# A change to a kernel

A Trainium2 kernel in raw Bass. Each change is traced through the code before it is run; then its result is given, and at the end why.

## The inputs

From the reference program:

~~~python
D_MODEL = 1024
BATCH = 1
SEQ = 512
DEPTH = 1
HG_HEADS = 4
HG_DIM = 128
HG_WIDTH = HG_HEADS * HG_DIM
CHUNK = 64
ATT_Q_HEADS = 8
ATT_KV_HEADS = 2
ATT_HEAD_DIM = 64
ATT_GROUP = ATT_Q_HEADS // ATT_KV_HEADS
ATT_WIDTH = ATT_Q_HEADS * ATT_HEAD_DIM
KV_WIDTH = ATT_KV_HEADS * ATT_HEAD_DIM
WINDOW = 128
BLOCK = 128
NUM_BUCKETS = 32
MAX_DISTANCE = 128
D_FF = 2816
N_MOD = 9
EPS = 1e-6
MIX_WIDTH = HG_WIDTH + ATT_WIDTH
IN_SPLITS = (HG_WIDTH, HG_WIDTH, HG_WIDTH, HG_WIDTH, HG_WIDTH, ATT_WIDTH, KV_WIDTH, KV_WIDTH)
D_IN = sum(IN_SPLITS)
kernel_name = "hybrid_hgrn2_swa_macaron_encoder"
_drawn_inputs = setup_inputs
def setup_inputs(seed: int = 0) -> dict:
    key = jax.random.key(seed)
    ks = jax.random.split(key, 16)
    L, D, F = DEPTH, D_MODEL, D_FF
    nrm = jax.random.normal
    return {
        "x": nrm(ks[0], (BATCH, SEQ, D), jnp.float32),
        "c": nrm(ks[1], (BATCH, D), jnp.float32),
        "w_ada": nrm(ks[2], (L, D, N_MOD * D), jnp.float32) * 0.02,
        "b_ada": nrm(ks[3], (L, N_MOD * D), jnp.float32) * 0.02,
        "norm_g": 1.0 + 0.02 * nrm(ks[4], (L, 3, D), jnp.float32),
        "w_ffn1_in": nrm(ks[5], (L, D, 2 * F), jnp.float32) * D ** -0.5,
        "w_ffn1_out": nrm(ks[6], (L, F, D), jnp.float32) * F ** -0.5,
        "w_ffn2_in": nrm(ks[7], (L, D, 2 * F), jnp.float32) * D ** -0.5,
        "w_ffn2_out": nrm(ks[8], (L, F, D), jnp.float32) * F ** -0.5,
        "w_mix_in": nrm(ks[9], (L, D, D_IN), jnp.float32) * D ** -0.5,
        "w_mix_out": nrm(ks[10], (L, MIX_WIDTH, D), jnp.float32) * MIX_WIDTH ** -0.5,
        "hgrn_lb": nrm(ks[11], (2, L + 1, HG_WIDTH), jnp.float32),
        "hgrn_norm_g": 1.0 + 0.02 * nrm(ks[12], (L, HG_WIDTH), jnp.float32),
        "qk_norm_g": 1.0 + 0.02 * nrm(ks[13], (L, 2, ATT_HEAD_DIM), jnp.float32),
        "attn_sink": 0.5 * nrm(ks[14], (L, ATT_Q_HEADS), jnp.float32),
        "rel_bias": 0.5 * nrm(ks[15], (NUM_BUCKETS, ATT_Q_HEADS), jnp.float32),
    }
def setup_inputs(seed=0):
    import zlib
    import numpy as np
    out = dict(_drawn_inputs(seed))
    spreads = {}
    factors = {'b_ada': 2.725,
     'norm_g': 7.524,
     'hgrn_lb': 4.606,
     'hgrn_norm_g': 8.0,
     'qk_norm_g': 8.0,
     'attn_sink': 8.0,
     'rel_bias': 4.103}
    for name, (base, spread) in spreads.items():
        noise = np.random.default_rng([zlib.crc32(name.encode()), seed]).standard_normal(out[name].shape)
        drawn = base * np.exp(spread * noise) if base else spread * noise
        out[name] = __import__('jax').numpy.asarray(drawn.astype(out[name].dtype))
    for name, factor in factors.items():
        out[name] = (out[name] * factor).astype(out[name].dtype)
    return out
~~~

## The kernel

This version passes the check below. Parts that the changes do not touch are left out, as marked.

~~~python
import math
from contextlib import ExitStack
import concourse.bass as bass
import numpy as np
from concourse import mybir
P = 128
TOK = 512
D = 1024
DT = D // P
TT = TOK // P
FF = 2816
FT = FF // P
FPAIRS = FT // 2
HH = 4
QH, KVH, DH = 8, 2, 64
GRP = QH // KVH
AW = QH * DH
HW_ = HH * P
D_IN = 5 * HW_ + AW + 2 * KVH * DH
WIN = 128
NB, MAXD = 32, 128
EPS = 1e-6
NEG = -1e30
ROW = 512
# ... lines 25 to 37 left out
R_QKG = 116
Z_FF, Z_FB, Z_Q, Z_AQ, Z_AK, Z_AV, Z_I, Z_G = 0, 4, 8, 12, 16, 17, 18, 22
LEVELS = 8
def bucket_table():
    table = np.zeros((NB + 1, ROW), np.float32)
    for i in range(ROW):
# ... lines 44 to 47 left out
        half = NB // 2
# ... lines 49 to 66 left out
def build(nc, x, c, w_ada, b_ada, norm_g, w_ffn1_in, w_ffn1_out, w_ffn2_in, w_ffn2_out,
# ... lines 68 to 72 left out
    AX = mybir.AxisListType
# ... lines 74 to 80 left out
    def at(name, shape, dt, offset):
        return nc.alloc_sbuf_tensor_at(name, shape, dt, offset=offset)
    def take(nbytes):
        here = top[0]
        top[0] += (nbytes + 63) // 64 * 64
        return here
    KB = 1024
# ... lines 88 to 94 left out
    O_RAW0, O_RAW1 = take(8 * KB), take(8 * KB)
# ... lines 96 to 101 left out
    ada_acc = at("ada_acc", [P, D], f32, o_ada + 16 * KB)
# ... lines 103 to 106 left out
    ident = at("ident", [P, P], f32, take(512))
    ones = at("ones", [P, P], f32, take(512))
    masks = at("masks", [P, LEVELS, P], mybir.dt.uint8, take(1024))
    vec = at("vec", [P, P], f32, take(512))
    modv = at("modv", [P, 9 * DT], f32, take(288))
    cact = at("cact", [P, DT], f32, take(32))
    fac = at("fac", [P, 3, DT], f32, take(96))
    gates = at("gates", [P, 3, DT], f32, take(96))
    eps_t = at("eps_t", [P, 1], f32, take(4))
    ind_qk = at("ind_qk", [P, 18], f32, take(72))
    lb_t = at("lb_t", [P, 8, 8], f32, take(256))
    lbv, omlb = lb_t[:, 6, :], lb_t[:, 7, :]
    sink_r = at("sink_r", [1, QH], f32, take(32))
# ... lines 120 to 125 stand in the diff
    rms0 = at("rms0", [P, 3, TT], f32, take(48))
    wbias = at("wbias", [P, 2, 2], f32, take(16))
    wb0 = at("wb0", [P, 4], f32, take(16))
    sel_b = at("sel_b", [10, 2, P], f32r, take(1024))
    region = take(0)
    region += (o_hi - region) % 2048
    x_nat = at("x_nat", [P, TT, D], f32, region + 64 * KB)
    scale_in = [at(f"scale_in{i}", [P, DT, 2 * P], f32, o) for i, o in enumerate((o_hi, o_lo + 8 * KB))]
    scale_half = [at(f"scale_half{i}", [P, 4, TOK], f32, o) for i, o in enumerate((o_hi + 8 * KB, o_ada))]
# ... lines 135 to 140 stand in the diff
    xn = at("xn", [P, TT, D], f32, region + 48 * KB)
    table = at("table", [NB + 1, ROW], f32, o_ada + 16 * KB)
    rows = at("rows", [P, P], f32, region + 82 * KB + 512)
    c_row = at("c_row", [DT, P], f32, region + 82 * KB)
    row8 = at("row8", [QH, ROW], f32, region + 80 * KB)
# ... lines 146 to 185 left out
    with ctx:
        bank = [ctx.enter_context(nc.psum_tensor(f"bank{i}", [P, TOK], f32)) for i in range(8)]
        def sem(name):
            return ctx.enter_context(nc.semaphore(name))
# ... lines 190 to 197 left out
        whi_done, wlo_done, stage_done = sem("whi_done"), sem("wlo_done"), sem("stage_done")
        consts_loaded, c_loaded, c_step = sem("consts_loaded"), sem("c_loaded"), sem("c_step")
        bias_consts = sem("bias_consts")
        rows_loaded = sem("rows_loaded")
        masks_loaded = sem("masks_loaded")
        x_loaded = [sem("x_loaded0"), sem("x_loaded1")]
# ... lines 204 to 210 stand in the diff
        first_split, first_used = sem("first_split"), sem("first_used")
        s_step, s_mm, shift_out = sem("s_step"), sem("s_mm"), sem("shift_out")
        p0_raw, wb_step, wb_sum, wb_done = (sem(n) for n in ("p0_raw", "wb_step", "wb_sum", "wb_done"))
        bias_mm, rowpad_done = sem("bias_mm"), sem("rowpad_done")
        bias_stored, rows_stored = sem("bias_stored"), sem("rows_stored")
        bias_loaded = [sem("bias_loaded0"), sem("bias_loaded1")]
        sink_step = sem("sink_step")
        lb_dve, lb_exp, qg_done = sem("lb_dve"), sem("lb_exp"), sem("qg_done")
# ... lines 219 to 221 left out
        class Norm:
            def __init__(self, r):
# ... lines 224 to 228 left out
                self.rt = sem(f"n{r}_rt")
                self.rinv, self.t = sem(f"n{r}_rinv"), sem(f"n{r}_t")
                self.hi, self.lo = sem(f"n{r}_hi"), sem(f"n{r}_lo")
                if r:
                    self.sq, self.ss = sem(f"n{r}_sq"), sem(f"n{r}_ss")
                    self.acc, self.bc = sem(f"n{r}_acc"), sem(f"n{r}_bc")
# ... lines 235 to 240 left out
        norms = [Norm(r) for r in range(3)]
        x_upd = [sem(f"x_upd{r}") for r in range(3)]
        fac_done = [sem(f"fac_done{r}") for r in range(3)]
# ... lines 244 to 304 left out
        XN_BANK = (4, 5, 6, 4, 5, 6, 4, 5)
        block = ctx.enter_context(nc.Block())
        @block.sync
        def _(sp):
            wa = w_ada[0].rearrange("(k p) m -> p k m", p=P)
            def load_scale(q, piece):
                sp.dma_start(scale_in[q][:, 4 * piece:4 * piece + 4, :],
                             wa[:, 4 * piece:4 * piece + 4, D + 2 * P * q:D + 2 * P * (q + 1)]
                             ).then_inc(first_ready[2 * q + piece], 16)
            def load_scale_half(piece):
                sp.dma_start(scale_half[piece][:], wa[:, 4 * piece:4 * piece + 4, D + TOK:2 * D]
                             ).then_inc(first_ready[4 + piece], 16)
            def load_shift(half, piece):
                sp.dma_start(shift_in[half][piece][:], wa[:, 4 * piece:4 * piece + 4, half * TOK:(half + 1) * TOK]
                             ).then_inc(first_ready[2 * half + piece], 16)
            def load_ada(v, kk):
                sp.wait_ge(acc_step, 8 * v + 2 * (kk - 1))
                sp.dma_start(ada[kk % 2][:], wa[:, 2 * kk:2 * kk + 2, bass.ds(v * D, D)]
                             ).then_inc(ada_ready[kk % 2], 16)
            def load_w(n, tiles, ready):
                dst = (w_first[n] if n < 2 else raw[n % 2])[:].rearrange("p (k m) -> p k m", k=DT)
                col = n % 2 * FF + n // 2 * 2 * P
                sp.dma_start(dst[:, tiles, :], ffns[0].w_in[:, tiles, col:col + 2 * P]).then_inc(ready, 16)
# ... lines 328 to 339 stand in the diff
            load_scale(1, 1)
            load_w(1, everything, raw_ready[1])
            load_scale_half(0)
            load_scale_half(1)
            sp.wait_ge(whi_done, 1)
            load_w(2, everything, raw_ready[0])
# ... lines 346 to 356 stand in the diff
            def load_ffn(f, with_ada):
                def load_in(i, u):
                    if f.r and isinstance(i, int) and (i, u) == (1, 0):
                        sp.wait_ge(norms[f.r].wacc, 1)
                    slot_free(f.n0 + 2 * i + u)
                    sp.dma_start(raw[u][:].rearrange("p (k m) -> p k m", k=DT),
                                 f.w_in[:, :, bass.ds(u * FF + i * (2 * P), 2 * P)]).then_inc(raw_ready[u], 16)
# ... lines 364 to 366 left out
                if with_ada:
                    sp.wait_ge(shift_out, 2)
# ... lines 369 to 404 left out
            sp.dma_start(masks[:], masks_c.ap()).then_inc(masks_loaded, 16)
            wmi = w_mix_in[0].rearrange("(k p) m -> p k m", p=P)
            wq = wmi[:, :, 5 * HW_:5 * HW_ + AW].rearrange("p k (g j d) -> p k g j d", g=KVH, j=GRP)
            for m in range(M_MIXIN):
                n = N_MIXIN + m
                if m == 2:
                    sp.wait_ge(norms[1].wacc, 1)
                slot_free(n)
                dst = raw[n % 2][:].rearrange("p (k m) -> p k m", k=DT)
                if 2 * m in (Z_AQ, Z_AQ + 2):
                    for jj in range(2):
                        for g in range(KVH):
                            col = jj * P + g * DH
                            sp.dma_start(dst[:, :, col:col + DH], wq[:, :, g, 2 * m - Z_AQ + jj, :]
                                         ).then_inc(raw_ready[n % 2], 16)
                else:
                    if 2 * m < Z_Q:
                        col = HW_ + 2 * m * P
                    elif 2 * m < Z_AQ:
                        col = (2 * m - Z_Q) * P
                    elif 2 * m == Z_AK:
                        col = 5 * HW_ + AW
                    else:
                        col = 3 * HW_ + (2 * m - Z_I) * P
# ... lines 429 to 458 left out
        def _(pool):
# ... lines 460 to 480 left out
            def norm_pool(nm):
                for q in range(1, nm.pool_adds):
                    pool.wait_ge(nm.sq, q + 1)
                    if q > 1:
                        pool.wait_ge(nm.acc, q - 1)
                    d, before = nm.order[q], nm.order[q - 1]
                    nc.gpsimd.tensor_tensor(sq[:, d, :], sq[:, d, :], sq[:, before, :], ALU.add).then_inc(nm.acc, 1)
            weight_bias(norms[1])
            norm_pool(norms[1])
            pool.wait_ge(acc_step, 72)
            nc.gpsimd.memset(a_diag[:], 0.0).then_inc(a_zero, 1)
            nc.gpsimd.memset(av[:, :, :, DH:DH + 1], 1.0).then_inc(a_zero, 1)
            pool.wait_ge(hg_prep, 16)
            nc.gpsimd.tensor_tensor(k_sum[:], zt(Z_FF, HH), zt(Z_FB, HH), ALU.add).then_inc(k_added, 1)
# ... lines 495 to 498 left out
        def _(a):
            sc = nc.scalar
            def whi(n, reg=None):
                m = n if reg is None else reg + n
                a.wait_ge(raw_ready[n % 2], raw_value(n) if reg is None else 8 * reg + raw_value(n))
                if n >= 2:
                    a.wait_ge(stage_done, m - 1)
                src = w_first[n] if reg is None and n < 2 else raw[n % 2]
                sc.activation(w_hi[n % 2][:], src[:], ACT.Copy).then_inc(whi_done, 1)
            for f in ffns:
                a.sem_inc(f.silu, 1 if f.r else 2)
            a.wait_ge(pool_set, 3)
            sc.activation(warm[:, 1:2], eps_t[:], ACT.Silu)
            a.wait_ge(pool_set, 5)
            for r0, src in ((R_BADA, b_ada.rearrange("o (r q) -> (o r) q", q=P)),
# ... lines 514 to 516 left out
                a.dma_start(rows[r0:r0 + src.shape[0], :], src).then_inc(rows_loaded, 16)
            for half in range(2):
                a.dma_start(rows[R_QKG:R_QKG + 2, half * DH:(half + 1) * DH], qk_norm_g[0]).then_inc(rows_loaded, 16)
            a.dma_start(sink_r[:], attn_sink).then_inc(bias_consts, 16)
            a.dma_start(table[:], table_c.ap()).then_inc(bias_consts, 16)
            a.dma_start(relb[0:NB, :], rel_bias).then_inc(bias_consts, 16)
            a.wait_ge(c_step, 1)
            sc.activation(cact[:], bank[2][:, 0:DT], ACT.Silu).then_inc(c_step, 1)
            sc.activation(warm[:, 2:3], eps_t[:], ACT.Sqrt)
            def square(t):
                a.wait_ge(x_loaded[t // 2], 16)
                sc.activation(xn[:, t, :], x_nat[:, t, :], ACT.Square, accum_out=rms0[:, 0, t:t + 1]).then_inc(xsq_done, 1)
            def evac_x(d):
                a.wait_ge(x_tr, d + 1)
                sc.activation(xT[:, d, :], bank[X_BANK[d]][:], ACT.Copy).then_inc(xT_act, 1)
            def first_hi(d):
                a.wait_ge(xn_tr, d + 1)
                a.wait_ge(fac_done[0], (1, 1, 2, 2, 3, 3, 3, 3)[d])
                sc.activation(h_hi[:, d, :], bank[XN_BANK[d]][:], ACT.Copy, scale=fac[:, 0, d:d + 1]
                              ).then_inc(norms[0].hi, 1)
            def first_t(d):
                a.wait_ge(norms[0].lo, d + 1)
                sc.activation(tmod[:, d, :], bank[XN_BANK[d]][:], ACT.Copy, scale=fac[:, 0, d:d + 1]
# ... lines 540 to 557 stand in the diff
            first_hi(0)
            first_hi(1)
            a.wait_ge(raw_ready[0], 16)
# ... lines 561 to 572 stand in the diff
            evac_x(3)
            evac_x(4)
            first_hi(4)
            first_hi(5)
            first_t(4)
            first_hi(6)
            first_t(5)
            first_hi(7)
# ... lines 581 to 592 left out
            for cc in range(2):
                ins = sc.activation(act[:, cc, :], bank[2 + cc][:], ACT.Copy)
            ins.then_inc(p0_raw, 1)
            whi(3)
            a.wait_ge(shift_out, 2)
            for d in range(4, DT):
                shifted_hi(d)
# ... lines 600 to 606 stand in the diff
                            bias_rows.unsqueeze(0).to_broadcast([P, QH * ROW])).then_inc(bias_stored, 16)
            def norm_square(nm, q):
                a.wait_ge(x_upd[nm.r - 1], q + 1)
                d = nm.order[q]
                sc.activation(sq[:, d, :], xT[:, d, :], ACT.Square).then_inc(nm.sq, 1)
            def norm_scaled(nm, q):
                a.wait_ge(x_upd[nm.r - 1], q + 1)
                a.wait_ge(fac_done[nm.r], 1)
                d = nm.order[q]
                sc.activation(nm.u_hi[:, d, :], xT[:, d, :], ACT.Copy, scale=fac[:, nm.r, d:d + 1]).then_inc(nm.uhi, 1)
            def load_sqrt():
                sc.activation(warm[:, 0:1], eps_t[:], ACT.Sqrt)
            def norm_root(nm):
                a.wait_ge(nm.ss, 1)
                sc.activation(rt4[:], nm.bank[:, 0:P], ACT.Sqrt, bias=eps_t[:], scale=1.0 / D).then_inc(nm.rt, 1)
            def norm_hi(nm):
                for q, d in enumerate(nm.order):
                    a.wait_ge(nm.t, q + 1)
                    if q == DT - 1:
                        sc.activation(rinv[:], nm.factor[:], ACT.Copy).then_inc(nm.rt, 1)
# ... lines 627 to 630 left out
                    sc.activation(h_hi[:, d, :], tmod[:, d, :], ACT.Identity,
                                  bias=modv[:, 3 * nm.r * DT + d:3 * nm.r * DT + d + 1]).then_inc(nm.hi, 1)
            def ffn_act(f, last):
# ... lines 634 to 637 left out
                first = 0
                if f.r:
                    nm, first = norms[f.r], 1
# ... lines 641 to 646 left out
                else:
# ... lines 648 to 655 left out
                    first = 2
# ... lines 657 to 814 left out
            def o_root(h):
                a.wait_ge(oh_ss, h + 1)
                sc.activation(rto[:, h, :], bank[h][:], ACT.Sqrt, bias=eps_t[:], scale=1.0 / P).then_inc(oh_rt, 1)
            def o_hi(h):
                a.wait_ge(oh_m, h + 1)
                sc.activation(h_hi[:, h, :], z[:, Z_Q + h, :], ACT.Copy).then_inc(mx_hi, 1)
# ... lines 821 to 839 left out
            for q, d in enumerate(FFN_ORDER):
                a.wait_ge(y_tr, q + 1)
                sc.activation(y[:, :, d * P:(d + 1) * P], bank[d][:].rearrange("p (t q) -> p t q", q=P),
                              ACT.Copy).then_inc(y_done, 1)
        @block.vector
        def _(v):
            ve = nc.vector
            def wlo(n, reg=None):
                v.wait_ge(whi_done, n + 1 if reg is None else reg + (n + 1))
                src = w_first[n] if reg is None and n < 2 else raw[n % 2]
                ve.tensor_tensor(w_lo[n % 2][:], src[:], as_f32(w_hi[n % 2][:]), ALU.subtract
                                 ).then_inc(wlo_done, 1)
            def ada_chunk(vec_no, kk, acc, chunk=None):
                if chunk is None:
                    chunk = ada[kk % 2]
                    v.wait_ge(ada_ready[kk % 2], 32 * vec_no + (16 * (kk // 2) - 48))
                for t in range(2):
                    k = 2 * kk + t
                    if k == 0:
                        ins = ve.tensor_scalar(acc, chunk[:, 0, :], cact[:, 0:1], None, ALU.mult)
                    else:
                        v.wait_ge(acc_step, 8 * vec_no + k)
                        ins = ve.scalar_tensor_tensor(acc, chunk[:, t, :], cact[:, k:k + 1], acc, ALU.mult, ALU.add)
# ... lines 863 to 873 stand in the diff
                return lb_t[:, i, :].rearrange("p (d h) -> p d h", d=2)
            def factor(r, vectors):
                v.wait_ge(ada_out, vectors)
                ve.scalar_tensor_tensor(fac[:, r, :], modv[:, (3 * r + 1) * DT:(3 * r + 2) * DT], 1.0,
                                        vec[:, R_NORMG + r * DT:R_NORMG + (r + 1) * DT], ALU.add, ALU.mult
                                        ).then_inc(fac_done[r], 1)
            def branch_gate(r):
                ve.tensor_scalar(gates[:, r, :], modv[:, (3 * r + 2) * DT:(3 * r + 3) * DT],
                                 1.0 if r == 1 else 0.5, None, ALU.mult).then_inc(fac_done[r], 1)
            def norm_add(nm, q):
                v.wait_ge(nm.sq, q + 1)
                v.wait_ge(nm.acc, q - 1)
                d, before = nm.order[q], nm.order[q - 1]
                ve.tensor_tensor(sq[:, d, :], sq[:, d, :], sq[:, before, :], ALU.add).then_inc(nm.acc, 1)
            def norm_root(nm):
                v.wait_ge(nm.rt, 1)
                ve.reciprocal(rinv4[:], rt4[:]).then_inc(nm.rinv, 1)
            def norm_t(nm, d):
                if d == nm.order[0]:
                    v.wait_ge(nm.bc, 1)
                    v.wait_ge(fac_done[nm.r], 1)
                ve.scalar_tensor_tensor(tmod[:, d, :], xT[:, d, :], fac[:, nm.r, d:d + 1], nm.factor[:],
                                        ALU.mult, ALU.mult).then_inc(nm.t, 1)
            def norm_lo(nm, q):
                v.wait_ge(nm.hi, q + 1)
                d = nm.order[q]
                ve.scalar_tensor_tensor(h_lo[:, d, :], tmod[:, d, :],
                                        modv[:, 3 * nm.r * DT + d:3 * nm.r * DT + d + 1],
                                        as_f32(h_hi[:, d, :]), ALU.add, ALU.subtract).then_inc(nm.lo, 1)
            def norm_ulo(nm, q):
                v.wait_ge(nm.uhi, q + 1)
                d = nm.order[q]
                ve.scalar_tensor_tensor(nm.u_lo[:, d, :], xT[:, d, :], fac[:, nm.r, d:d + 1],
                                        as_f32(nm.u_hi[:, d, :]), ALU.mult, ALU.subtract).then_inc(nm.ulo, 1)
# ... lines 908 to 912 left out
            def norm_evict(nm, outs):
                v.wait_ge(nm.rt, 2)
                v.wait_ge(nm.wsum, 1)
# ... lines 916 to 946 stand in the diff
                ve.tensor_tensor_reduce(out=xn[:, t, :], in0=x_nat[:, t, :], in1=x_nat[:, t, :], scale=1.0,
                                        scalar=0.0, op0=ALU.mult, op1=ALU.add, accum_out=rms0[:, 0, t:t + 1]
                                        ).then_inc(xsq_done, 1)
            def first_lo(d):
                v.wait_ge(norms[0].hi, d + 1)
                ve.scalar_tensor_tensor(h_lo[:, d, :], bank[XN_BANK[d]][:], fac[:, 0, d:d + 1], as_f32(h_hi[:, d, :]),
                                        ALU.mult, ALU.subtract).then_inc(norms[0].lo, 1)
            def shifted_lo(d):
                v.wait_ge(norms[0].hi, DT + d + 1)
                ve.scalar_tensor_tensor(h_lo[:, d, :], tmod[:, d, :], modv[:, d:d + 1], as_f32(h_hi[:, d, :]),
                                        ALU.add, ALU.subtract).then_inc(norms[0].lo, 1)
# ... lines 958 to 988 stand in the diff
            scale_step(1)
# ... lines 990 to 997 stand in the diff
                shift_step(0, k)
            first_lo(6)
            first_lo(7)
            for k in range(3, DT):
                shift_step(0, k)
# ... lines 1003 to 1015 stand in the diff
                    if k == 0:
                        ins = ve.tensor_scalar(wb_acc[:, u, :], w[:, 0, :], modv[:, 0:1], None, ALU.mult)
                    else:
                        v.wait_ge(wb_step, 8 * u + k)
                        ins = ve.scalar_tensor_tensor(wb_acc[:, u, :], w[:, k, :], modv[:, k:k + 1], wb_acc[:, u, :],
                                                      ALU.mult, ALU.add)
                    ins.then_inc(wb_step, 1)
            def first_pair(f):
                v.wait_ge(p0_raw, 3)
                for cc in range(2):
                    ve.scalar_tensor_tensor(act[:, cc, :], act[:, cc, :], wb0[:, 2 + cc:3 + cc], raw_gate[:, cc, :],
                                            ALU.add, ALU.mult)
            def ffn_dve(f, with_ada, last):
                def pair(i, vec_no=None, q=0, finish=False, last=False, early=None):
# ... lines 1030 to 1045 left out
                    if vec_no is not None:
                        ada_chunk(vec_no, 2 * q + 1, ada_acc[:])
                def alo(j, s):
                    v.wait_ge(f.ahi, j + 1)
                    ve.tensor_tensor(a_lo[s][:], act[:, bass.ds(2 * j, 2), :], as_f32(a_hi[s][:]), ALU.subtract
                                     ).then_inc(f.alo, 1)
                if with_ada:
                    wlo(f.n0 + 3)
                    shift_product(0)
                    pair(1, 2, 0, early=lambda f: shift_product(1))
                    v.wait_ge(wb_sum, 1)
                    ve.tensor_copy(wb0[:], bank[4][:, 0:4]).then_inc(wb_done, 1)
# ... lines 1058 to 1068 stand in the diff
                        pair(2 * i + 2, i + 2, 1)
                    pair(FPAIRS - 2, 6, 0, True)
                else:
# ... lines 1072 to 1077 left out
                if with_ada:
                    pair(FPAIRS - 1, 6, 1, last=True)
                    v.wait_ge(ada_out, 6)
# ... lines 1081 to 1099 left out
                v.wait_ge(fac_done[f.r], 2 if f.r else 4)
                nm = norms[1]
                for q, d in enumerate(FFN_ORDER):
# ... lines 1103 to 1106 left out
                    ve.scalar_tensor_tensor(xT[:, d, :], bank[d][:], gates[:, f.r, d:d + 1], xT[:, d, :],
                                            ALU.mult, ALU.add).then_inc(x_upd[f.r], 1)
# ... lines 1109 to 1142 left out
            def double_part(b, h0, heads, d, keys):
                n = heads * TOK // (2 * b)
                first = h0 * TOK // b
                tb = totals(d, b)[:, first:first + 2 * n].rearrange("p (n two) -> p n two", two=2)
                arr, which = (zt((Z_FF, Z_FB)[d], HH), d) if keys else (qp[d], 1 - d)
                part = halves(arr[:, h0:h0 + heads].rearrange("p h t -> p (h t)"), b)[:, :, which, :]
# ... lines 1149 to 1228 left out
            def maximum(u):
                n, j, g, h = unit(u)
                w = key_tiles(n)
                first = P if n == 0 else 0
# ... lines 1233 to 1356 left out
        def _(pe):
            te = nc.tensor
# ... lines 1359 to 1362 left out
            def stage_k8(s, banks, middle=None):
                for cc in range(2):
                    if cc and middle:
                        middle()
                    for k in range(DT):
                        col = k * 2 * P + cc * P
# ... lines 1369 to 1385 left out
            def norm_total(nm):
                pe.wait_ge(nm.acc, DT - 1)
# ... lines 1388 to 1397 left out
            def stage_u(s, banks, nm):
                for q, k in enumerate(nm.order):
                    pe.wait_ge(nm.ulo, q + 1)
                    for cc in range(2):
                        col = k * 2 * P + cc * P
# ... lines 1403 to 1412 left out
                for cc in range(2):
                    ins = te.matmul(nm.wbank[:, cc:cc + 1], nm.prod[:, 0, cc * P:(cc + 1) * P], ones[:, 0:1],
# ... lines 1415 to 1418 left out
            te.transpose(bank[2][:, 0:DT], c_row[:], ident[0:DT, 0:DT]).then_inc(c_step, 1)
            def ada_sum(vec_no, acc=ada_acc, b0=4):
                pe.wait_ge(acc_step, 8 * vec_no + 8)
                if not isinstance(vec_no, int):
# ... lines 1423 to 1429 stand in the diff
                for t in rows:
                    ins = te.transpose(dst[:, t * P:(t + 1) * P], src[:, t, d * P:(d + 1) * P], ident[:])
                return ins
            def turn_x(d):
# ... lines 1434 to 1468 stand in the diff
                s, b0 = u % 2, 2 * (u % 2)
                for k in tiles:
                    pe.wait_ge(norms[0].hi, count + k + 1)
                    for cc in range(2):
                        te.matmul(bank[b0 + cc][:], w_hi[s][:, cols(k, cc)], h_hi[:, k, :], start=(k == 0), stop=False)
            def lo_hi(u, tiles):
                s, b0 = u % 2, 2 * (u % 2)
                for k in tiles:
                    for cc in range(2):
                        ins = te.matmul(bank[b0 + cc][:], w_lo[s][:, cols(k, cc)], h_hi[:, k, :], start=False, stop=False)
                return ins
            def hi_lo(u, tiles, count=0):
                s, b0 = u % 2, 2 * (u % 2)
                for k in tiles:
                    pe.wait_ge(norms[0].lo, count + k + 1)
                    for cc in range(2):
# ... lines 1485 to 1525 stand in the diff
            pe.wait_ge(xT_act, 3)
            turn_xn(4)
            pe.wait_ge(norms[0].t, 4)
            turn_x(3)
            turn_x(4)
            pe.wait_ge(wlo_done, 2)
            lo_hi(1, range(4)).then_inc(first_used, 1)
# ... lines 1533 to 1539 stand in the diff
                    turn_xn(7)
                hi_hi(0, tiles)
                lo_hi(0, tiles)
                ins = hi_lo(0, tiles)
            ins.then_inc(stage_done, 1)
            hi_hi(1, (4, 5))
            pe.wait_ge(norms[0].t, 7)
            turn_x(5)
# ... lines 1548 to 1557 stand in the diff
                pe.wait_ge(wb_step, 16)
                pe.wait_ge(xT_act, DT)
                for i in range(4):
                    ins = te.matmul(bank[4][:, i:i + 1], wb_acc[:, i // 2, (i % 2) * P:(i % 2 + 1) * P], ones[:, 0:1],
                                    start=True, stop=True)
                ins.then_inc(wb_sum, 1)
            def first_whole(f):
                pe.wait_ge(whi_done, 3)
                pe.wait_ge(p0_raw, 1)
# ... lines 1567 to 1573 stand in the diff
                hi_lo(2, range(4, DT), DT).then_inc(stage_done, 1)
                pe.wait_ge(wlo_done, 4)
                pe.wait_ge(p0_raw, 2)
                stage_k8(1, (bank[2], bank[3]))
            def ffn_pe(f, with_ada, between):
                def pair(i, vec_no=None, middle=None):
                    pe.wait_ge(wlo_done, 2 * i + (f.n0 + 1))
                    pe.wait_ge(f.silu, i + 1)
                    stage_k8(0, (bank[0], bank[1]), middle)
                    if vec_no is not None:
                        ada_sum(vec_no)
                    up(i)
                def up(i):
                    pe.wait_ge(wlo_done, 2 * i + (f.n0 + 2))
                    pe.wait_ge(f.act, i + 1)
                    stage_k8(1, (bank[2], bank[3]))
                if f.r:
                    pe.wait_ge(wlo_done, f.n0 + 1)
                    pe.wait_ge(f.silu, 1)
                    stage_u(f.n0 % 2, (bank[0], bank[1]), norms[f.r])
                    pe.wait_ge(wlo_done, f.n0 + 2)
                    pe.wait_ge(f.act, 1)
                    stage_h((f.n0 + 1) % 2, (bank[2], bank[3]), norms[f.r])
                if with_ada:
# ... lines 1598 to 1604 left out
                    pe.wait_ge(ada_out, 6)
# ... lines 1606 to 1608 left out
                def out_stage(j, s, first=False, last=False):
                    pe.wait_ge(wlo_done, j + (f.n1 + 1))
                    pe.wait_ge(f.alo, j + 1)
                    for q, d in enumerate(FFN_ORDER):
# ... lines 1613 to 1615 left out
                        for t in range(2):
                            col = t * D + d * P
# ... lines 1618 to 1805 left out
            def values(h):
                pe.wait_ge(far_act, h + 1)
                pe.wait_ge(far_dve, h + 1)
                for t in range(TT):
                    for s in range(TT):
                        if s == t:
                            part = a_diag[:, h, t * P:(t + 1) * P]
                        elif s == t ^ 1:
                            part = at1[h][:, s, :]
                        else:
                            part = at2[h % 2][:, s, (t % 2) * P:(t % 2 + 1) * P]
# ... lines 1817 to 1837 left out
            def out_part(m, tiles, halves=range(2)):
                s = (N_MIXOUT + m) % 2
                for cc in halves:
                    for k in tiles:
                        if m == 0 and cc == 0 and k < HH:
                            pe.wait_ge(mx_lo, k + 1)
                        col = k * 2 * P + cc * P
# ... lines 1845 to 1887 left out
~~~

## The check

Each version is built for the chip and then run in the instruction-level simulator with its race detector on. The run must end, and the outputs must be finite and agree with the reference within bounds. A version can fail by a data race, a semaphore race, a deadlock, NaN or inf, wrong values, a read of memory that it has not written, or a refusal by the build. The simulator fills memory that was never written with NaN and refuses most reads of bytes that still belong to an earlier tile. The race detector takes semaphore waits and drains, with what follows from them, as order. Queue order serves between TensorE's matmuls and transposes, except in the row-tile case below; on another engine it does not order a compute instruction's write after an earlier compute instruction's read, whatever the distance. It also counts as data races, when nothing orders them, two engines on one PSUM bank and 32-partition quadrant, reads included; two matmuls from different row tiles of one tiling mode into one bank and quadrant; and two Pool instructions in which different Q7 cores both read or both write the same 16 partitions, the cores being counted from each operand's start partition. A wait on an engine's compute instruction covers its earlier compute instructions. Most reads of SBUF or PSUM bytes last written under another tensor's name are refused, padding included.

## Change 1, to the kernel above

~~~diff
--- before.py
+++ after.py
@@ -120,6 +120,7 @@
     sink_b = at("sink_b", [P, QH], f32, take(32))
     neg_sink = at("neg_sink", [P, QH], f32, take(32))
     qg8 = at("qg8", [P, 1], f32, take(4))
+    ada_col = at("ada_col", [P, DT], f32, take(32))
     relb = at("relb", [NB + 1, QH], f32, take(32))
     st = at("softmax_stats", [P, 5, 32], f32, take(640))
     warm = at("warm", [P, 3], f32, take(12))
@@ -135,6 +136,7 @@
     shift_in = [[at(f"shift_in{h}{i}", [P, 4, TOK], f32, o) for i, o in enumerate(pair)] for h, pair in enumerate(
         ((o_ada + 8 * KB, region + 4 * KB), (o_ada, region + 48 * KB)))]
     scale_acc = at("scale_acc", [P, TOK], f32, O_RAW1)
+    quarter_acc = [at(f"quarter_acc{q}", [P, 2 * P], f32, O_RAW1 + (2 + q) * KB) for q in range(2)]
     raw_gate = at("raw_gate", [P, 2, TOK], f32, region + 56 * KB)
     w_first = [at(f"w_first{u}", [P, 2048], f32, region + (32 + 8 * u) * KB) for u in range(2)]
     wb_acc = at("wb_acc", [P, 2, 2 * P], f32, region + 12 * KB)
@@ -204,7 +206,7 @@
         pool_set = sem("pool_set")
         ada_ready = [sem("ada_ready0"), sem("ada_ready1")]
         first_ready = [sem(f"ada_first_ready{i}") for i in range(7)]
-        acc_step, ada_mm, ada_out = sem("acc_step"), sem("ada_mm"), sem("ada_out")
+        acc_step, ada_mm, ada_red, ada_out = sem("acc_step"), sem("ada_mm"), sem("ada_red"), sem("ada_out")
         vec_step = sem("vec_step")
         x_tr, xT_act = sem("x_tr"), sem("xT_act")
         xsq_done, xn_done, xn_tr = (sem(n) for n in ("xsq_done", "xn_done", "xn_tr"))
@@ -328,12 +330,12 @@
             everything = slice(0, DT)
             sp.dma_start(c_row[:], c.rearrange("o (t q) -> (o t) q", q=P)).then_inc(c_loaded, 16)
             sp.dma_start(ident[:], ident_c.ap()).then_inc(consts_loaded, 16)
+            load_scale(0, 0)
+            load_scale(0, 1)
             for half in range(2):
                 sp.dma_start(x_nat[:, 2 * half:2 * half + 2, :],
                              x[0].rearrange("(t p) d -> p t d", p=P)[:, 2 * half:2 * half + 2, :]
                              ).then_inc(x_loaded[half], 16)
-            load_scale(0, 0)
-            load_scale(0, 1)
             load_w(0, slice(0, 4), first_ready[6])
             load_w(0, slice(4, DT), raw_ready[0])
             load_scale(1, 0)
@@ -346,11 +348,10 @@
             sp.wait_ge(s_mm, 1)
             load_shift(0, 0)
             load_shift(0, 1)
-            sp.wait_ge(s_step, 8)
+            sp.wait_ge(s_mm, 4)
             load_shift(1, 0)
             sp.wait_ge(xn_tr, DT)
             load_shift(1, 1)
-            sp.wait_ge(s_mm, 3)
             load_w(3, everything, raw_ready[1])
             def slot_free(n):
                 sp.wait_ge(wlo_done, n - 1)
@@ -540,18 +541,16 @@
                               ).then_inc(norms[0].t, 1)
             def shifted_hi(d):
                 sc.activation(h_hi[:, d, :], tmod[:, d, :], ACT.Identity, bias=modv[:, d:d + 1]).then_inc(norms[0].hi, 1)
-            square(0)
             a.wait_ge(vec_step, 1)
             sc.activation(vec[:], bank[0][:, 0:P], ACT.Copy).then_inc(vec_step, 1)
+            square(0)
             square(2)
             a.wait_ge(xsq_done, TT)
             sc.activation(rms0[:, 1, :], rms0[:, 0, :], ACT.Sqrt, bias=eps_t[:], scale=1.0 / D).then_inc(norms[0].rt, 1)
             a.wait_ge(norms[0].rinv, 1)
-            sc.activation(xn[:, 0, :], x_nat[:, 0, :], ACT.Copy, scale=rms0[:, 2, 0:1]).then_inc(xn_done, 1)
+            sc.activation(xn[:, 0, :], x_nat[:, 0, :], ACT.Copy, scale=rms0[:, 2, 0:1]).then_inc(norms[0].rt, 1)
             a.wait_ge(sink_step, 1)
-            sc.activation(sink_b[:], bank[6][:, 0:QH], ACT.Copy).then_inc(sink_step, 1)
-            a.wait_ge(bias_mm, 1)
-            sc.activation(row8[:], bank[0][0:QH, :], ACT.Copy).then_inc(rowpad_done, 1)
+            sc.activation(sink_b[:], bank[0][:, 0:QH], ACT.Copy).then_inc(sink_step, 1)
             evac_x(0)
             a.wait_ge(first_ready[6], 16)
             sc.activation(w_hi[0][:, 0:4 * 2 * P], w_first[0][:, 0:4 * 2 * P], ACT.Copy).then_inc(first_split, 1)
@@ -561,12 +560,14 @@
             sc.activation(w_hi[0][:, 4 * 2 * P:], w_first[0][:, 4 * 2 * P:], ACT.Copy).then_inc(whi_done, 1)
             first_t(0)
             first_t(1)
+            a.wait_ge(bias_mm, 1)
+            sc.activation(row8[:], bank[3][0:QH, :], ACT.Copy).then_inc(rowpad_done, 1)
+            whi(1)
+            first_hi(2)
+            first_hi(3)
             evac_x(1)
             a.wait_ge(rowpad_done, 1)
             a.dma_start(bias_rows.rearrange("(h j) -> h j", h=QH), row8[:]).then_inc(rows_stored, 16)
-            first_hi(2)
-            first_hi(3)
-            whi(1)
             evac_x(2)
             first_t(2)
             first_t(3)
@@ -600,7 +601,7 @@
             for d in range(5, DT):
                 evac_x(d)
             def late_start():
-                a.wait_ge(lb_dve, 4)
+                a.wait_ge(lb_dve, 5)
                 sc.activation(lb_t[:, 3:5, :], lb_t[:, 1:3, :], ACT.Exp).then_inc(lb_exp, 1)
                 a.wait_ge(rows_stored, 16)
                 a.dma_start(shear.rearrange("(p e) -> p e", p=P)[:, 0:QH * ROW],
@@ -863,11 +864,16 @@
                     ins.then_inc(acc_step, 1)
             def ada_finish(vec_no, j, b0=4):
                 v.wait_ge(ada_mm, vec_no + 1)
-                ve.tensor_tensor(modv[:, bass.ds(j * DT, DT)], bank[b0][:, 0:DT], vec[:, bass.ds(j * DT, DT)], ALU.add
+                for half in range(2):
+                    ve.tensor_reduce(ada_col[:, 4 * half:4 * half + 4], bank[b0 + half][:].rearrange("p (t q) -> p t q", q=P),
+                                     AX.X, ALU.add).then_inc(ada_red, 1)
+                v.wait_ge(ada_red, 2 * vec_no + 2)
+                ve.tensor_tensor(modv[:, bass.ds(j * DT, DT)], ada_col[:], vec[:, bass.ds(j * DT, DT)], ALU.add
                                  ).then_inc(ada_out, 1)
             for f in ffns:
                 v.sem_inc(f.act, 1 if f.r else 2)
             v.sem_inc(acc_step, 16)
+            v.sem_inc(ada_red, 4)
             v.sem_inc(ada_out, 2)
             l0 = vec[:, R_LB:R_LB + 16].rearrange("p (d l h) -> p l d h", d=2, l=2)
             def dh(i):
@@ -916,31 +922,34 @@
                 ve.tensor_copy(wbias[:, nm.r - 1, :], nm.wbank[:, 0:2]).then_inc(nm.ev, 1)
                 for cc in range(2):
                     ve.tensor_tensor(outs[cc], bank[cc][:], rinv[:], ALU.mult).then_inc(nm.ev, 1)
-            def first_step(j, out, chunks, k):
-                chunk = chunks[k // 4][:, k % 4, :]
-                if k == 0:
-                    ins = ve.tensor_scalar(out, chunk, cact[:, 0:1], None, ALU.mult)
+            def first_step(step, out, chunk, k, first=0):
+                if k == first:
+                    ins = ve.tensor_scalar(out, chunk, cact[:, k:k + 1], None, ALU.mult)
                 else:
-                    v.wait_ge(s_step, 8 * j + k)
+                    v.wait_ge(s_step, step + k - first)
                     ins = ve.scalar_tensor_tensor(out, chunk, cact[:, k:k + 1], out, ALU.mult, ALU.add)
                 ins.then_inc(s_step, 1)
+            def quarter_step(q, k):
+                if k % 4 == 0:
+                    v.wait_ge(first_ready[2 * q + k // 4], 16)
+                first_step((0, 8)[q], quarter_acc[q][:], scale_in[q][:, k, :], k, (0, 4)[q])
             def scale_step(k):
                 if k % 4 == 0:
                     v.wait_ge(first_ready[4 + k // 4], 16)
-                first_step(0, scale_acc[:], scale_half, k)
+                first_step(12, scale_acc[:], scale_half[k // 4][:, k % 4, :], k)
             def shift_step(half, k):
                 if k % 4 == 0:
                     v.wait_ge(first_ready[2 * half + k // 4], 32)
-                first_step(1 + half, ada_acc[:, half * TOK:(half + 1) * TOK], shift_in[half], k)
+                first_step((20, 28)[half], ada_acc[:, half * TOK:(half + 1) * TOK], shift_in[half][k // 4][:, k % 4, :], k)
             def first_factor(tiles, sums):
                 for d, src in zip(tiles, sums):
                     ins = ve.scalar_tensor_tensor(fac[:, 0, d:d + 1], src, modv[:, DT + d:DT + d + 1],
                                                   vec[:, R_NORMG + d:R_NORMG + d + 1], ALU.add, ALU.mult)
                 ins.then_inc(fac_done[0], 1)
             def shift_finish(half):
-                v.wait_ge(s_mm, 4 + half)
+                v.wait_ge(s_mm, 5 + half)
                 tiles = slice(4 * half, 4 * half + 4)
-                ve.tensor_tensor(modv[:, tiles], bank[7][:, 8 + 4 * half:12 + 4 * half], vec[:, tiles], ALU.add
+                ve.tensor_tensor(modv[:, tiles], bank[7][:, 10 + 4 * half:14 + 4 * half], vec[:, tiles], ALU.add
                                  ).then_inc(shift_out, 1)
             def square(t):
                 v.wait_ge(x_loaded[t // 2], 16)
@@ -958,31 +967,34 @@
             def split_first(tiles):
                 ve.tensor_tensor(w_lo[0][:, tiles], w_first[0][:, tiles], as_f32(w_hi[0][:, tiles]), ALU.subtract
                                  ).then_inc(wlo_done if tiles.start else first_split, 1)
+            v.wait_ge(c_step, 2)
+            for k in range(DT):
+                quarter_step(0, k)
             square(1)
-            square(3)
             v.wait_ge(vec_step, 2)
             ve.tensor_scalar(modv[:, DT:2 * DT], vec[:, DT:2 * DT], 1.0, None, ALU.add).then_inc(lb_dve, 1)
+            v.wait_ge(lb_dve, 1)
+            v.wait_ge(s_mm, 1)
+            first_factor((0, 1), (bank[7][:, 0:1], bank[7][:, 1:2]))
+            square(3)
             v.wait_ge(norms[0].rt, 1)
             ve.reciprocal(rms0[:, 2, :], rms0[:, 1, :]).then_inc(norms[0].rinv, 1)
             v.wait_ge(norms[0].rinv, 1)
             for t in range(1, TT):
                 ve.tensor_scalar(xn[:, t, :], x_nat[:, t, :], rms0[:, 2, t:t + 1], None, ALU.mult).then_inc(xn_done, 1)
-            v.wait_ge(lb_dve, 1)
-            v.wait_ge(s_mm, 1)
-            first_factor((0, 1), (bank[7][:, 0:1], bank[3][:, 0:1]))
             v.wait_ge(first_split, 1)
             split_first(slice(0, 4 * 2 * P))
             first_lo(0)
             first_lo(1)
             v.wait_ge(whi_done, 1)
             split_first(slice(4 * 2 * P, 2048))
-            ve.tensor_tensor(dh(0), l0[:, 0], l0[:, 1], ALU.max).then_inc(lb_dve, 1)
+            for k in range(4, DT):
+                quarter_step(1, k)
+            v.wait_ge(s_mm, 2)
+            ve.tensor_tensor(modv[:, DT + 2:DT + 4], modv[:, DT + 2:DT + 4], bank[7][:, 2:4], ALU.add).then_inc(lb_dve, 1)
             v.wait_ge(lb_dve, 2)
-            ve.tensor_tensor(dh(1), l0[:, 0], dh(0), ALU.subtract).then_inc(lb_dve, 1)
-            ve.tensor_tensor(dh(2), l0[:, 1], dh(0), ALU.subtract).then_inc(lb_dve, 1)
-            ve.tensor_scalar(qg8[:], vec[:, R_QKG:R_QKG + 1], DH ** -0.5, None, ALU.mult).then_inc(qg_done, 1)
-            v.wait_ge(s_mm, 2)
-            first_factor((2, 3), (bank[7][:, 2:3], bank[3][:, 2:3]))
+            v.wait_ge(s_mm, 3)
+            first_factor((2, 3), (bank[7][:, 4:5], bank[7][:, 5:6]))
             first_lo(2)
             first_lo(3)
             scale_step(0)
@@ -990,8 +1002,8 @@
             wlo(1)
             for k in range(2, DT):
                 scale_step(k)
-            v.wait_ge(s_mm, 3)
-            first_factor(range(4, DT), [bank[7][:, d:d + 1] for d in range(4, DT)])
+            v.wait_ge(s_mm, 4)
+            first_factor(range(4, DT), [bank[7][:, d + 2:d + 3] for d in range(4, DT)])
             first_lo(4)
             first_lo(5)
             for k in range(3):
@@ -1003,13 +1015,17 @@
             shift_step(1, 0)
             shift_finish(0)
             wlo(2)
-            for k in range(1, 4):
+            for k in range(1, DT):
                 shift_step(1, k)
-            for d in range(4):
+            shifted_lo(0)
+            shift_finish(1)
+            for d in range(1, DT):
                 shifted_lo(d)
-            shift_finish(1)
-            for d in range(4, DT):
-                shifted_lo(d)
+            ve.tensor_tensor(dh(0), l0[:, 0], l0[:, 1], ALU.max).then_inc(lb_dve, 1)
+            v.wait_ge(lb_dve, 3)
+            ve.tensor_tensor(dh(1), l0[:, 0], dh(0), ALU.subtract).then_inc(lb_dve, 1)
+            ve.tensor_tensor(dh(2), l0[:, 1], dh(0), ALU.subtract).then_inc(lb_dve, 1)
+            ve.tensor_scalar(qg8[:], vec[:, R_QKG:R_QKG + 1], DH ** -0.5, None, ALU.mult).then_inc(qg_done, 1)
             def shift_product(u):
                 w = w_first[u][:].rearrange("p (k m) -> p k m", k=DT)
                 for k in range(DT):
@@ -1058,11 +1074,11 @@
                     pair(2, 2, 1, early=first_pair)
                     v.wait_ge(lb_exp, 1)
                     ve.tensor_tensor(lb_t[:, 5, :], lb_t[:, 3, :], lb_t[:, 4, :], ALU.add).then_inc(lb_dve, 1)
-                    v.wait_ge(lb_dve, 5)
+                    v.wait_ge(lb_dve, 6)
                     ve.reciprocal(lb_t[:, 0, :], lb_t[:, 5, :]).then_inc(lb_dve, 1)
-                    v.wait_ge(lb_dve, 6)
+                    v.wait_ge(lb_dve, 7)
                     ve.tensor_tensor(lbv, lb_t[:, 3, :], lb_t[:, 0, :], ALU.mult).then_inc(lb_dve, 1)
-                    v.wait_ge(lb_dve, 7)
+                    v.wait_ge(lb_dve, 8)
                     ve.tensor_scalar(omlb, lbv, -1.0, 1.0, ALU.mult, ALU.add).then_inc(lb_dve, 1)
                     with v.Fori(1, (FPAIRS - 3) // 2) as i:
                         pair(2 * i + 1, i + 2, 0, True)
@@ -1423,7 +1439,8 @@
                     pe.wait_ge(xT_act, DT)
                 pe.wait_ge(ada_out, vec_no)
                 for t in range(DT):
-                    ins = te.matmul(bank[b0][:, t:t + 1], acc[:, t * P:(t + 1) * P], ones[:, 0:1], start=True, stop=True)
+                    ins = te.transpose(bank[b0 + t // 4][:, t % 4 * P:(t % 4 + 1) * P],
+                                       acc[:, t * P:(t + 1) * P], ident[:])
                 ins.then_inc(ada_mm, 1)
             pe.sem_inc(ada_mm, 2)
             def turn(dst, src, d, rows=range(TT)):
@@ -1434,35 +1451,41 @@
                 turn(bank[X_BANK[d]], x_nat, d).then_inc(x_tr, 1)
             def turn_xn(d):
                 turn(bank[XN_BANK[d]], xn, d).then_inc(xn_tr, 1)
-            def scale_quarter(q, piece):
-                pe.wait_ge(first_ready[2 * q + piece], 16)
-                for k in range(4 * piece, 4 * piece + 4):
-                    for i in range(2):
-                        ins = te.matmul(bank[(7, 3)[i]][:, 2 * q:2 * q + 1], scale_in[q][:, k, i * P:(i + 1) * P],
-                                        cact[:, k:k + 1], start=(k == 0), stop=(k == DT - 1))
-                if piece:
-                    ins.then_inc(s_mm, 1)
+            def column_sums(step, acc, col, n=4):
+                pe.wait_ge(s_step, step)
+                for i in range(n):
+                    ins = te.matmul(bank[7][:, col + i:col + i + 1], acc[:, i * P:(i + 1) * P], ones[:, 0:1],
+                                    start=True, stop=True)
+                ins.then_inc(s_mm, 1)
+            def half_quarter():
+                pe.wait_ge(first_ready[2], 16)
+                for i in range(2):
+                    for k in range(4):
+                        ins = te.matmul(bank[7][:, 2 + i:3 + i], scale_in[1][:, k, i * P:(i + 1) * P],
+                                        cact[:, k:k + 1], start=(k == 0), stop=(k == 3))
+                ins.then_inc(s_mm, 1)
+            pe.wait_ge(rows_loaded, 16 * 6)
+            te.transpose(bank[0][:, 0:P], rows[:], ident[:]).then_inc(vec_step, 1)
+            pe.wait_ge(pool_set, 7)
+            column_sums(8, quarter_acc[0], 0, 2)
             pe.wait_ge(x_loaded[0], 16)
             turn(bank[1], x_nat, 0, (0, 1))
             pe.wait_ge(c_step, 2)
             turn(bank[2], x_nat, 1, (0, 1))
-            pe.wait_ge(rows_loaded, 16 * 6)
-            te.transpose(bank[0][:, 0:P], rows[:], ident[:]).then_inc(vec_step, 1)
+            pe.wait_ge(bias_consts, 48)
+            pe.wait_ge(vec_step, 2)
+            te.matmul(bank[3][0:QH, :], relb[:], table[:], start=True, stop=True).then_inc(bias_mm, 1)
+            te.matmul(bank[0][:, 0:QH], ones[0:1, :], sink_r[:], start=True, stop=True).then_inc(sink_step, 1)
             pe.wait_ge(x_loaded[1], 16)
             turn(bank[1], x_nat, 0, (2, 3)).then_inc(x_tr, 1)
             turn(bank[2], x_nat, 1, (2, 3)).then_inc(x_tr, 1)
-            scale_quarter(0, 0)
-            pe.wait_ge(pool_set, 7)
-            pe.wait_ge(bias_consts, 48)
-            pe.wait_ge(vec_step, 2)
-            te.matmul(bank[0][0:QH, :], relb[:], table[:], start=True, stop=True).then_inc(bias_mm, 1)
-            te.matmul(bank[6][:, 0:QH], ones[0:1, :], sink_r[:], start=True, stop=True).then_inc(sink_step, 1)
-            scale_quarter(0, 1)
-            pe.wait_ge(xn_done, TT)
-            turn_xn(0)
-            turn_xn(1)
-            pe.wait_ge(sink_step, 2)
-            turn_xn(2)
+            pe.wait_ge(norms[0].rt, 2)
+            for rows_done, part in ((1, (0, 1)), (2, (2,)), (3, (3,))):
+                pe.wait_ge(xn_done, rows_done)
+                for d in range(3):
+                    ins = turn(bank[XN_BANK[d]], xn, d, part)
+                    if rows_done == 3:
+                        ins.then_inc(xn_tr, 1)
             def cols(k, cc):
                 return slice(k * 2 * P + cc * P, k * 2 * P + (cc + 1) * P)
             def hi_hi(u, tiles, count=0):
@@ -1485,41 +1508,26 @@
                         ins = te.matmul(bank[b0 + cc][:], w_hi[s][:, cols(k, cc)], h_lo[:, k, :],
                                         start=False, stop=(k == DT - 1))
                 return ins
-            def column_sums(step, acc, col):
-                pe.wait_ge(s_step, step)
-                for i in range(4):
-                    ins = te.matmul(bank[7][:, col + i:col + i + 1], acc[:, i * P:(i + 1) * P], ones[:, 0:1],
-                                    start=True, stop=True)
-                ins.then_inc(s_mm, 1)
-            def second_shift_sums():
-                pe.wait_ge(s_step, 20)
-                pe.wait_ge(first_ready[3], 32)
-                for i in range(4):
-                    te.matmul(bank[7][:, 12 + i:13 + i], ada_acc[:, TOK + i * P:TOK + (i + 1) * P], ones[:, 0:1],
-                              start=True, stop=False)
-                    for k in range(4, DT):
-                        ins = te.matmul(bank[7][:, 12 + i:13 + i], shift_in[1][1][:, k - 4, i * P:(i + 1) * P],
-                                        cact[:, k:k + 1], start=False, stop=(k == DT - 1))
-                ins.then_inc(s_mm, 1)
-            pe.wait_ge(rowpad_done, 1)
+            pe.wait_ge(sink_step, 2)
             pe.wait_ge(xT_act, 1)
             pe.wait_ge(first_split, 1)
             hi_hi(0, (0, 1))
+            pe.wait_ge(fac_done[0], 1)
+            half_quarter()
             pe.wait_ge(first_split, 2)
             lo_hi(0, (0, 1))
             hi_lo(0, (0, 1))
             pe.wait_ge(norms[0].t, 1)
             turn_xn(3)
-            pe.wait_ge(fac_done[0], 1)
-            scale_quarter(1, 0)
+            column_sums(12, quarter_acc[1], 4, 2)
             pe.wait_ge(norms[0].t, 2)
             turn_x(2)
-            scale_quarter(1, 1)
+            pe.wait_ge(wlo_done, 1)
             hi_hi(0, (2, 3))
             lo_hi(0, (2, 3))
             hi_lo(0, (2, 3))
             pe.wait_ge(xT_act, 2)
-            pe.wait_ge(fac_done[0], 2)
+            pe.wait_ge(rowpad_done, 1)
             pe.wait_ge(whi_done, 2)
             hi_hi(1, range(4))
             hi_lo(1, range(4))
@@ -1533,7 +1541,7 @@
             pe.wait_ge(xT_act, 5)
             turn_xn(5)
             turn_xn(6)
-            column_sums(8, scale_acc, 4)
+            column_sums(20, scale_acc, 6)
             for tiles in ((4, 5), (6, 7)):
                 if tiles[0] == 6:
                     pe.wait_ge(norms[0].t, 5)
@@ -1548,10 +1556,10 @@
             turn_x(6)
             lo_hi(1, (4, 5))
             hi_lo(1, (4, 5))
+            column_sums(28, ada_acc, 10)
             pe.wait_ge(norms[0].t, 8)
             turn_x(7)
             hi_hi(1, (6, 7))
-            column_sums(16, ada_acc, 8)
             lo_hi(1, (6, 7))
             hi_lo(1, (6, 7)).then_inc(stage_done, 1)
             def shift_sums():
@@ -1567,7 +1575,7 @@
                 hi_hi(2, range(4), DT)
                 pe.wait_ge(wlo_done, 3)
                 lo_hi(2, range(4))
-                second_shift_sums()
+                column_sums(36, ada_acc[:, TOK:2 * TOK], 14)
                 hi_lo(2, range(4), DT)
                 hi_hi(2, range(4, DT), DT)
                 lo_hi(2, range(4, DT))
~~~

### Trace

1. Hunks in order, no judgement.
- `ada_col` [P, 8], 32 bytes; `quarter_acc[0..1]`, 1 KiB each at `O_RAW1` + 2 and + 3 KiB; semaphore `ada_red`.
- SP: `load_scale(0, *)` moves ahead of the x loads; the waits before the shift loads become `s_mm` 1 and 4, and the `s_mm` 3 wait before `load_w(3)` goes.
- ACT: `square(0)` moves after the `vec` copy; `xn[:, 0]` increments `norms[0].rt`; the sink is read from bank 0, `row8` from bank 3; `whi(1)` moves ahead of `first_hi(2)`; `late_start` waits `lb_dve` 5.
- DVE: `ada_finish` reduces two banks into `ada_col`; `first_step` is renumbered; `quarter_step` is new; bank 7 columns shift by 2; the `dh` and `qg8` work moves later; `lb_dve` thresholds go up by 1.
- PE: `ada_sum` becomes transposes into banks `b0` and `b0 + 1`; `column_sums` and `half_quarter` replace `scale_quarter`; `second_shift_sums` goes; xn is turned by rows.

2. `ada_red` counts. Start 4 from `v.sem_inc(ada_red, 4)`, two increments per call, wait `2 * vec_no + 2`: vec 2 waits 6, vec 3 waits 8, vec 5 waits 14. They match. Could the next reduce overwrite `ada_col` before the add has read it? The reduce waits `ada_mm`, which PE raises after `pe.wait_ge(ada_out, vec_no)`, and `ada_out` is incremented by that add. Ordered.

3. `ada_sum` values. `te.transpose` puts acc[q, t*128+p] at [p, q] of block t; the free-axis sum gives the column sum. One output is 128 columns of a bank, and each reduce has one PSUM input, legal by the PSUM page. Callers with another `b0` lie in left-out lines, so bank `b0 + 1` there stays unseen.

4. `s_step` by hand. Quarter 0: steps 0 to 7 give 8, with k=1 waiting 1 and k=7 waiting 7. Quarter 1: first=4, step 8; k=4 makes 9, k=5 waits 9, k=7 makes 12. Scale: 12 to 20; k=1 waits 13. Shift 0: 20 to 28. Shift 1: 28 to 36. PE waits 8, 12, 20, 28, 36. All match.

5. `s_mm` by hand. `column_sums(8)` makes 1, `half_quarter` 2, `column_sums(12)` 3, `(20)` 4, `(28)` 5, `(36)` 6. DVE waits 1, 2, 3, 4, and `5 + half`. Columns of bank 7: 0-1, 2-3, 4-5, 6-9, 10-13, 14-17; the readers use `0:2`, `2:4`, `4:6`, `d + 2` for d=4..7, and `10 + 4 * half`. They agree.

6. Input buffers. Is `scale_in[0]` free of DVE readers before ACT may reuse bytes at `o_hi`? ACT passes `a.wait_ge(xsq_done, TT)` before any split; the fourth increment needs DVE's `square(3)`, behind all eight quarter-0 steps, and a wait covers earlier instructions. `scale_in[1]` at `o_lo + 8 KB` is read by PE (k 0-3) and DVE (k 4-7); `first_lo(4)` on DVE comes after its waits for `s_mm` 2 and 3. `load_w(3)` over `O_RAW1` follows `s_mm` 4, after the last reads of both `quarter_acc` and `scale_acc`. `load_shift(1, 0)` at `o_ada` follows the `scale_half[1]` reads through the same wait. Closed.

7. `first_ready` values. Quarter waits ask 16 on indices 0, 1, 2, 3; the second loads reach 32. `load_shift(0, *)` is issued after `s_mm` 1, hence after DVE's waits on 0 and 1; `load_shift(1, *)` after `s_mm` 4, hence after the waits on 2 and 3. No wait can be met by the wrong load.

8. Banks 0 and 3. PE writes the sink to bank 0 after `vec_step` 2, the ACT copy of `vec`. `hi_hi(0, (0, 1))` reuses bank 0 after `sink_step` 2, and `hi_hi(1, range(4))` takes banks 2 and 3 after `rowpad_done`. `X_BANK` is left out, so `turn_x(2)` against bank 3 stays unsettled.

9. Bank 7, PE against DVE; each PE write needs every earlier DVE read ordered before it.
- Columns 0-1: DVE reads them in `first_factor((0, 1), ...)`, which raises `fac_done[0]` to 1. PE runs `pe.wait_ge(fac_done[0], 1)` and then `half_quarter()`. Ordered.
- Columns 2-3: DVE order is `quarter_step(1, 4..7)` (`s_step` 12), `v.wait_ge(s_mm, 2)`, then `ve.tensor_tensor(modv[:, DT + 2:DT + 4], ..., bank[7][:, 2:4], ALU.add)`, raising `lb_dve` to 2. The next PE writer of bank 7 is `column_sums(12, quarter_acc[1], 4, 2)`. Which wait puts it after that read?
- PE's waits after `half_quarter` are `first_split` 2, the `norms[0].lo` waits of `hi_lo` (1 and 2), `norms[0].t` 1, and `s_step` 12. `first_split` 2 and the `lo` increments come from DVE work before the quarter-1 steps. `norms[0].t` 1 is ACT's `first_t(0)`, which waits `lo` 1. `s_step` 12 comes from `quarter_step(1, 7)`, issued before the read. PE has no wait on `lb_dve`, and its waits between the two are listed in full.
- So once `s_mm` is 2 and `s_step` is 12, DVE may read bank 7 columns 2-3 while PE writes columns 4-5 on all 128 partitions. The Trainium skill's PSUM page says that disjoint columns still collide: a TensorE write and a VectorE read in the same bank and quadrant must be kept apart by semaphores.

10. The remaining bank 7 writes of `column_sums`. `column_sums(20)` waits `s_step` 20, raised by scale steps behind `first_factor((2, 3))`. `column_sums(28)` waits shift steps behind the factor for d 4-7. `column_sums(36)` waits `s_step` 36, whose shift-1 steps follow `shift_finish(0)`. All ordered, so among these the gap is only at `column_sums(12)`.

11. Progress and counts. `lb_dve`: 1 for the +1, 2 for the half sum, 3, 4, 5 for `dh`, then 6, 7, 8; the ACT wait 5 and DVE waits 6, 7, 8 fit. `xn_tr` gets 3 from the row loop and 5 from later turns, 8 in all. Row 0 of xn is covered by `norms[0].rt` 2, rows 1 to 3 by `xn_done` 1 to 3. `whi(1)`, now earlier, depends on a load that SP issues before its first wait for ACT. No cycle shows in the printed lines.

12. Weighing. Counts, indices and buffer reuse close. The one fault is in step 9: the DVE read of bank 7 columns 2-3 has no order against the PE write of `column_sums(12, ...)`. It rests on missing semaphore order, so a detector based on that order should report it on any schedule, in the opening phase before any output exists. The values would probably be right otherwise. The forecast is a data race on PSUM bank 7.

Verdict before the run: it fails with a data race (chance of passing: 6 in 100).

### Result

The version failed with a data race.

~~~text
PsumBankConflict: PSUM bank conflict (core 0): PE WRITE(bank7) and the earlier DVE READ(bank7) both use PSUM bank 7, partitions 0-31, and nothing orders them: the earlier instruction is DVE instruction #28 and engine PE is only synchronized with DVE instructions through #27.
Prior Instruction I-1462 : DVE TensorTensor wait:S[s_mm]>=2 out=[dt.float32@modv_69_set+10:[[72, 128], [1, 2]]] in=[dt.float32@modv_69_set+10:[[72, 128], [1, 2]], dt.float32@bank7_set+2:[[512, 128], [1, 2]]] op=AluOpType.add  update:S[lb_dve]++1
Current Instruction I-2796 :  PE Matmult wait:S[s_step]>=12 out=[dt.float32@bank7_set+4:[[512, 128], [1, 1]]] in=[dt.float32@ones_66_set:[[128, 128], [1, 1]], dt.float32@quarter_acc1_99_set:[[256, 128], [1, 128]]] start_tensor_calc=True stop_tensor_calc=True tile_size=(128, 128) tile_position=(0, 0) 
~~~

## Trying a fix

Step 9 found this fault: DVE instruction #28, the TensorTensor reading `bank7` offset 2, against the PE Matmult writing offset 4, whose wait is `s_step` 12. PE is synchronized only through DVE #27. PE must wait for that read's own increment, `lb_dve` 2.

~~~diff
--- before.py
+++ after.py
@@ -1520,4 +1520,5 @@
             pe.wait_ge(norms[0].t, 1)
             turn_xn(3)
+            pe.wait_ge(lb_dve, 2)
             column_sums(12, quarter_acc[1], 4, 2)
             pe.wait_ge(norms[0].t, 2)
~~~

The increment of `lb_dve` to 2 belongs to the DVE read itself, so the write to columns 4-5 now follows it. No cycle arises: that read needs `s_mm` 2, which `half_quarter()` raises earlier on PE. Later `lb_dve` increments come after DVE's own wait for 2. The other bank 7 writes of `half_quarter` and `column_sums` are already ordered by `fac_done[0]` and `s_step`. Left-out layouts, the banks in `X_BANK` and the earlier `whi(1)` remain the risk. Chance of passing: 88 in 100.

The patched version passed the check.

The pass confirms the missing order: PE now waits for the DVE read's own increment, so this cures the fault in the simulator; the patched version was not run on a chip. Reading columns 2-3 before `quarter_step(1, 7)` would be another place to mend, untested here. The pass also covers the left-out layouts that the forecast kept as a risk.

## Why change 1 failed

The deciding rule is the PSUM page's, in the Trainium skill: two engines are kept apart by bank and quadrant, so disjoint columns do not help. Before the change, PE waited for `fac_done[0]` 1, raised by DVE's read of the first sums, before `scale_quarter(1, 0)`, and no separate read of a half sum existed.

A run on a chip could be harmed. The PSUM page measures a TensorE write overlapping a VectorE read in one bank and quadrant as `PSUM_COLLISION`, mostly with wrong data read. Whether the two overlap in time here was not run.

The trace in hindsight. Step 9 decided it: it named the read, the write and the count that is reached one instruction too early. Step 2 has a false count, and steps 10 and 11 are inexact.

Step 2: "vec 5 waits 14". By `2 * vec_no + 2` it waits 12; 14 belongs to vec 6. The conclusion that the counts match stands, since vec 5's two increments bring `ada_red` to 12.

Step 10 says that the shift-1 steps follow `shift_finish(0)`. `shift_step(1, 0)` comes before it and only k 1 to 7 follow, but the step that makes `s_step` 36 is k 7, so the order holds. Step 11 ends the `lb_dve` count at 8; the `omlb` instruction raises it to 9, and the printed waits still fit.

Steps 3 and 8 left callers with another `b0` and the `X_BANK` list open as unseen. The patched version keeps those lines, so in the simulator neither fails. The run that passed showed no second fault.

To carry over. When a change adds an access to a PSUM bank that another engine also uses, check that semaphore waits, directly or through other engines, order it against that engine's accesses to the same bank and 32-partition quadrant, even when the columns are disjoint. A count raised by an instruction before the access does not show that the access is done.
